# A change to a kernel

A Trainium2 kernel in Tile. Each change is traced through the code before it is run; then its result is given, and at the end why.

## The inputs

From the reference program:

~~~python
D_MODEL = 1024
BATCH = 1
SEQ = 2048
DEPTH = 1
N_Q_HEADS = 16
N_KV_HEADS = 2
HEAD_DIM = 64
Q_GROUP = N_Q_HEADS // N_KV_HEADS
ATTN_WIDTH = N_Q_HEADS * HEAD_DIM
KV_WIDTH = N_KV_HEADS * HEAD_DIM
WINDOW = 128
BLOCK = 128
NEG_INF = -1e30
NUM_BUCKETS = 32
MAX_DISTANCE = 128
POOL_WINDOWS = (2, 4, 8, 16)
N_POOL_GROUPS = 4
POOL_WIDTH = D_MODEL
POOL_GROUP_WIDTH = POOL_WIDTH // N_POOL_GROUPS
DEEPNORM_ALPHA = (2 * DEPTH) ** 0.25
DEEPNORM_BETA = (8 * DEPTH) ** -0.25
LN_EPS = 1e-5
SPLITS = (ATTN_WIDTH, KV_WIDTH, KV_WIDTH, ATTN_WIDTH, POOL_WIDTH, POOL_WIDTH, D_MODEL, D_MODEL)
IN_WIDTH = sum(SPLITS)
kernel_name = "hybrid_swa_sink_pool_deepnorm_adaln"
_drawn_inputs = setup_inputs
def setup_inputs(seed: int = 0) -> dict:
    key = jax.random.key(seed)
    ks = jax.random.split(key, 16)
    f32 = jnp.float32
    n = lambda k, shape: jax.random.normal(k, shape, f32)
    return {
        "x": n(ks[0], (BATCH, SEQ, D_MODEL)),
        "c": n(ks[1], (BATCH, D_MODEL)),
        "rel_bias": 0.5 * n(ks[2], (NUM_BUCKETS, N_Q_HEADS)),
        "w_ada": 0.1 * D_MODEL ** -0.5 * n(ks[3], (DEPTH, D_MODEL, 3 * D_MODEL)),
        "b_ada": 0.01 * n(ks[4], (DEPTH, 3 * D_MODEL)),
        "w_in": D_MODEL ** -0.5 * n(ks[5], (DEPTH, D_MODEL, IN_WIDTH)),
        "sinks": n(ks[6], (DEPTH, N_Q_HEADS)),
        "w_pool_mix": POOL_GROUP_WIDTH ** -0.5 * n(ks[7], (DEPTH, N_POOL_GROUPS, POOL_GROUP_WIDTH, POOL_GROUP_WIDTH)),
        "pool_scale": 1.0 + 0.1 * n(ks[8], (DEPTH, POOL_WIDTH)),
        "w_attn_proj": DEEPNORM_BETA * ATTN_WIDTH ** -0.5 * n(ks[9], (DEPTH, ATTN_WIDTH, D_MODEL)),
        "w_pool_proj": DEEPNORM_BETA * POOL_WIDTH ** -0.5 * n(ks[10], (DEPTH, POOL_WIDTH, D_MODEL)),
        "w_out": DEEPNORM_BETA * D_MODEL ** -0.5 * n(ks[11], (DEPTH, D_MODEL, D_MODEL)),
        "ln_gain": 1.0 + 0.02 * n(ks[12], (DEPTH, D_MODEL)),
        "ln_bias": 0.02 * n(ks[13], (DEPTH, D_MODEL)),
    }
def setup_inputs(seed=0):
    import zlib
    import numpy as np
    out = dict(_drawn_inputs(seed))
    spreads = {}
    factors = {'c': 4.439,
     'rel_bias': 8.0,
     'w_ada': 4.447,
     'b_ada': 8.0,
     'sinks': 8.0,
     'pool_scale': 7.063,
     'w_attn_proj': 3.191,
     'ln_gain': 2.89,
     'ln_bias': 2.747}
    for name, (base, spread) in spreads.items():
        noise = np.random.default_rng([zlib.crc32(name.encode()), seed]).standard_normal(out[name].shape)
        drawn = base * np.exp(spread * noise) if base else spread * noise
        out[name] = __import__('jax').numpy.asarray(drawn.astype(out[name].dtype))
    for name, factor in factors.items():
        out[name] = (out[name] * factor).astype(out[name].dtype)
    return out
~~~

## The kernel

This version passes the check below. Parts that the changes do not touch are left out, as marked.

~~~python
import math
from contextlib import ExitStack
from itertools import cycle
import numpy as np
import concourse.bass as bass
import concourse.tile as tile
from concourse import mybir
from concourse.masks import make_identity
from concourse._compat import with_exitstack
F32 = mybir.dt.float32
F32R = mybir.dt.float32r
AF = mybir.ActivationFunctionType
# ... lines 13 to 15 left out
P = 128
D = 1024
S = 2048
KT = D // P
CH = 512
# ... lines 21 to 23 left out
HD = 64
# ... lines 25 to 30 left out
POOL_W = (2, 4, 8, 16)
# ... lines 32 to 71 left out
):
    nc = tc.nc
    pe, act, dve, pool, sp = (Ordered(tc, e) for e in (nc.tensor, nc.scalar, nc.vector, nc.gpsimd, nc.sync))
    dp = ctx.enter_context(tc.tile_pool(name="dp", bufs=1, space=DRAM))
    cp = ctx.enter_context(tc.tile_pool(name="cp", bufs=1))
    ps = ctx.enter_context(tc.tile_pool(name="ps", bufs=1, space=PSUM))
    wp = ctx.enter_context(tc.tile_pool(name="wp", bufs=1))
# ... lines 79 to 84 left out
    psc = cp.tile([P, KT], F32, name="psc")
    carry = cp.tile([P, KT, 16], F32, name="carry")
# ... lines 87 to 89 left out
    own = cp.tile([P, 2, P], mybir.dt.int8, name="own")
    mask = cp.tile([P, P], F32, name="mask")
    wmix_d = dp.tile([KT, P, KT, P], F32, name="wmix_d")
# ... lines 93 to 100 left out
    gate_d = dp.tile([KT, P], F32, name="gate_d")
    set_names = ("B11", "T1", "T2", "B21", "T3", "B22", "T4", "B12")
    KEPT = ("T1", "T2", "T3", "B22")
    def set_store(name):
        return {n: dp.tile([2, P, 2, CH], F32, name=f"{name}_{n}") for n in set_names}
# ... lines 106 to 108 left out
    pin_d = [set_store(f"pin{s}") for s in range(2)]
    gates_d = {n: dp.tile([2, KT, 2, P, CH], F32, name=f"{n}_d") for n in ("ag", "pg", "ma", "mp")}
    wide_d = dp.tile([KT, 2, P, CH], F32, name="wide_d")
    y_d = dp.tile([2, KT, 2, P, CH], F32, name="y_d")
    def cols(t, n):
        return t[:, n * CH : (n + 1) * CH]
    def as32(ap):
        return ap.bitcast(F32)
    def low(engine, dst, src, hi):
        engine.tensor_tensor(dst, src, as32(hi), ALU.subtract)
    def mm(*args, **kw):
        pe.matmul(*args, **kw)
    def mm3(acc, whi, wlo, uhi, ulo, start, stop, **kw):
        mm(acc, whi, uhi, start=start, stop=False, **kw)
        mm(acc, whi, ulo, start=False, stop=False, **kw)
        mm(acc, wlo, uhi, start=False, stop=stop, **kw)
    stage_ps = []
    def bank(tag="mm"):
        if tag == "mm":
            return ps.tile([P, CH], F32, tag=tag, bufs=4, name=tag)
        pl, bufs = stage_ps[-1]
        return pl.tile([P, CH], F32, tag=tag, bufs=bufs[tag], name=tag)
    class Pools:
        def __init__(self, name, lg=2, pt=1, pv=1, **bufs):
            self.name, self.bufs, self.turns = name, bufs, {}
            self.banks = {"lg": lg, "pt": pt, "pv": pv}
        def __enter__(self):
            self.stack = ExitStack()
            self.t = self.stack.enter_context(tc.tile_pool(name=self.name, bufs=1, reuse_waits="tile"))
            banks = tc.tile_pool(name=f"{self.name}_ps", bufs=1, space=PSUM, reuse_waits="tile")
# ... lines 139 to 142 left out
        def weights(self):
            return wp.tile([P, 4, CH], F32, tag="W", bufs=2, name="W")
        def last(self, own):
            return (self.t if own else wp).tile([P, CH], F32, tag="A22", bufs=2, name="A22")
        def split(self):
            return wp.tile([P, D], F32R, tag="wset", bufs=4, name="w_set")
        def turn_of(self, ring):
            return next(self.turns[ring]) if ring in self.turns else None
        def spare(self, dt=F32, ring="spare"):
            room = self.turn_of(ring)
            if room is not None:
                return room
            return self.t.tile([P, D], dt, tag="spare", bufs=self.bufs["spare"], name="spare")
        def c(self, name="c", dt=F32, tag="c"):
            return self.t.tile([P, CH], dt, tag=tag, bufs=self.bufs[tag], name=name)
        def p(self, name):
            return self.c(name, tag="p")
    def split_set(name, i, src, n=1, eng=None):
# ... lines 161 to 170 left out
    def sums_to(ph, store, i, load, work=None, eng=pool):
# ... lines 172 to 174 left out
        def fetch():
            b.extend((ph.spare(), ph.spare()))
            b.reverse()
            for r in (1, 0):
                load(b[r], r)
        def sub(out, a, c):
            return lambda: eng.tensor_tensor(x(*out), x(*a), x(*c), ALU.subtract)
# ... lines 182 to 186 left out
        at = 7.5 if work else 4
# ... lines 188 to 196 left out
        for at, name, z in puts:
            todo.append((at, lambda name=name, z=z: put(sp, store, name, i, x(*z))))
        return sorted(todo, key=lambda t: t[0])
    def load_raw(store, i):
        def load(x, r):
            for c in range(2):
                sp.dma_start(cols(x, c), store[(("B11", "B12"), ("B21", "B22"))[r][c]][i // 2, :, i % 2, :])
        return load
    class Quad:
        def __init__(self, srcs, consume, ahead=None):
            self.srcs, self.consume, self.ahead = srcs, consume, ahead
        def load(self, ph, own, q=nc.sync, e=nc.gpsimd):
            self.w, self.a22 = ph.weights(), ph.last(own)
# ... lines 210 to 225 left out
        def sum1(self, e):
            e.tensor_tensor(self.w[:, 1, :], self.w[:, 2, :], self.a22, ALU.add)
        def mid(self, e=nc.gpsimd):
            x = self.w
            e.tensor_tensor(x[:, 1, :], x[:, 1, :], x[:, 0, :], ALU.subtract)
            e.tensor_tensor(x[:, 2, :], x[:, 0, :], x[:, 2, :], ALU.subtract)
        def late(self, e=nc.gpsimd):
            x = self.w
            e.tensor_tensor(x[:, 3, :], x[:, 3, :], x[:, 1, :], ALU.subtract)
# ... lines 235 to 244 left out
    def halves(hi, lo):
# ... lines 246 to 248 left out
    def pair_split(ph, raw, a=nc.scalar, d=nc.vector):
        hi, lo = ph.split(), ph.split()
        a.copy(by_two(hi), raw)
        low(d, by_two(lo), raw, by_two(hi))
        return halves(hi, lo)
    def half_split(ph, raw):
        s = ph.split()
        hi, lo = s[:, 0:CH], s[:, CH:]
        nc.scalar.copy(hi, raw)
        low(nc.vector, lo, raw, hi)
        return hi, lo
    def product(acc, w, name, first=False, i0=0, i1=4):
        t = sets[name]
        hi, lo = w
        for n, (part, u) in enumerate(((hi, 0), (hi, 1), (lo, 0))):
            for i in range(i0, i1):
                mm(
                    acc,
# ... lines 267 to 283 left out
    def back(ph, grp, opened, nxt, own, tick):
# ... lines 285 to 289 left out
        for q, (a, b, c, w, *copy) in zip(grp, opened):
# ... lines 291 to 300 left out
            else:
# ... lines 302 to 306 left out
                nc.vector.tensor_tensor(c, c, u2, ALU.add)
                nc.scalar.copy(p5, b)
            tick()
            if len(copy) < 2:
                (dve if q.ahead else nc.vector).tensor_tensor(b, c, p5, ALU.add)
# ... lines 312 to 317 left out
        def ask(q):
            defer(1, lambda: q.load(ph, own, nc.sync, None))
# ... lines 320 to 324 left out
        def with_t3(x):
# ... lines 326 to 328 left out
            (dve if q.ahead else nc.vector).tensor_tensor(p5, c, p5, ALU.add)
# ... lines 330 to 340 left out
        if grp[0].ahead:
            third(1)
            with_b22(0, lambda: lasts.extend(half_split(ph, q.a22) for q in grp))
# ... lines 344 to 348 left out
        for q, b, c, p5 in st:
            product(c, lasts.pop(0) if lasts else half_split(ph, q.a22), "T4")
# ... lines 351 to 358 left out
    def finish_pairs(ph, grp, opened, tick):
# ... lines 360 to 365 left out
        def begin(x):
            q, (a, b, _, _) = grp[x], opened[x]
# ... lines 368 to 374 left out
        for x, q in enumerate(grp):
# ... lines 376 to 379 left out
            nc.vector.tensor_tensor(b, c, p5, ALU.add)
# ... lines 381 to 385 left out
            nc.vector.tensor_tensor(p5, c, p5, ALU.add)
# ... lines 387 to 403 left out
    def ring(ph, groups, opened, hooks, nxt, after, by_pairs=False):
# ... lines 405 to 413 left out
        for gi, grp in enumerate(groups):
            pos[:] = [gi, 0]
            own = gi % 2 == 0 and gi + 1 < len(groups)
# ... lines 417 to 419 left out
            back(ph, grp, opened, (groups + [nxt])[gi + 1], own, tick)
# ... lines 421 to 426 left out
    def steps(hooks, groups, start, todo):
        sizes = [5 * len(g) + 2 * len(n) for g, n in zip(groups, groups[1:] + [[]])]
        for offset, f in todo:
# ... lines 430 to 436 left out
        (9, "B21", 1), (11, "T3", 0), (12, "T3", 1), (14, "B22", 0), (15, "B22", 1), (17, "T4", 0), (18, "T4", 1),
    )
    SPLIT_AT = (2, 3, 4, 5, 8, 9, 11, 12, 13, 14, 15, 16, 17, 18)
    FETCH_AT = {"B11": -2, "T1": -1, "T2": 3, "B21": 8, "T3": 10, "B22": 12, "T4": 13}
    def set_steps(ph, store):
        todo = []
        def raw(name, half):
            return as32(sets[name][:, 2 * half : 2 * half + 2, 1, :])
        def fetch(name, half):
            sp.dma_start(raw(name, half), store[name][half])
        def split(name, half):
            t = sets[name][:, 2 * half : 2 * half + 2]
            act.copy(t[:, :, 0, :], raw(name, half))
            low(dve, t[:, :, 1, :], raw(name, half), t[:, :, 0, :])
        for at, (_, name, half) in zip(SPLIT_AT, PLAN):
            todo.append((FETCH_AT[name], lambda n=name, h=half: fetch(n, h)))
            todo.append((at, lambda n=name, h=half: split(n, h)))
        return sorted(todo, key=lambda t: t[0])
    def planned(hooks, ph, store, last, pending={}, groups=()):
        if last:
            pending["steps"] = set_steps(ph, store)
        for p, f in pending["steps"]:
            if (p < 14) == last:
                at = (-1, p) if last else (0, p - 14)
                if p < 0:
                    at = (-2, 14 + p) if len(groups) > 1 else (-1, 0)
                hooks.setdefault(at, []).append(f)
        return hooks
    def kv_quad(s):
        vts = []
        def consume(ph, mi, t, src):
            if mi == 0:
                if t == 0:
                    place_kv(ph)
                    if s:
                        v_last.append(ph.c("vl"))
                        sp.dma_start(v_last[0][:, 0:P], v_last_d)
                take_k(ph, s, t, src)
            else:
                vt = ph.c("vt")
                nc.scalar.copy(vt, src)
                vts.append((t, vt))
        def turn(ph, i):
# ... lines 480 to 495 stand in the diff
        return Quad((mix_row(m), mix_row(m + 1)), None)
    def raw_mix_quad(m):
        def consume(ph, mi, t, src):
            x = ph.c("sig")
            nc.scalar.copy(x, src)
            if t:
                nc.scalar.copy(carry[:, m + mi, :], x[:, CH - 16 :])
            defer(2, lambda: sp.dma_start(wide_d[m + mi, t], x))
        return Quad((mix_row(m), mix_row(m + 1)), consume)
    def mix_row(m):
        return wmix_d[m].rearrange("p k d -> p (k d)")
    def gate_quad(s, name, base, m, kind):
        def consume(ph, mi, t, src):
            g = ph.c("sig")
            if kind:
                nc.scalar.activation(g, src, AF.Silu)
                if kind == "scaled":
                    nc.vector.tensor_scalar(g, g, psc[:, m + mi : m + mi + 1], None, ALU.mult)
            else:
                nc.scalar.copy(g, src)
            defer(2, lambda: sp.dma_start(gates_d[name][s, m + mi, t], g))
        return Quad((win[base + m], win[base + m + 1]), consume)
    def wide(ph, i):
        return ph.t.tile([P, D], F32, tag=f"wide{i}", bufs=1, name=f"wide{i}")
    def gates_ahead(name, s, m, raw):
        g = {}
        def ahead(ph, turn):
            for mi, t in (((0, 0), (1, 1)), ((0, 1), (1, 0)))[turn]:
                x = g[mi, t] = ph.c("g")
                sp.dma_start(x, gates_d[name][s, m + mi, t])
                if raw:
                    wait = {(0, 0): 2, (1, 1): 3, (0, 1): 2, (1, 0): 4}[mi, t]
                    defer(wait, lambda x=x: nc.scalar.activation(x, x, AF.Sigmoid))
        return g, ahead
    unused = []
    def use_up(left=0):
        while len(unused) > left:
            unused.pop(0)()
    def two_behind(use):
        def consume(ph, mi, t, src):
            use_up(1)
            unused.append(lambda: use(ph, mi, t, src))
        return consume
    def attn_quad(s, m):
        g, ahead = gates_ahead("ma", s, m, True)
        def consume(ph, mi, t, src):
            k = m + mi
            if k not in ta:
                ta[k] = wide(ph, k)
            dve.tensor_tensor(ta[k][:, t * CH : (t + 1) * CH], src, g.pop((mi, t)), ALU.mult)
        return Quad((wap[m], wap[m + 1]), two_behind(consume), ahead)
    def pool_quad(s, m):
        gates, ahead = gates_ahead("mp", s, m, True)
        def consume(ph, mi, t, src):
            g = gates.pop((mi, t))
            dve.tensor_tensor(g, src, g, ALU.mult)
            dst = ta[m + mi][:, t * CH : (t + 1) * CH]
            dve.tensor_tensor(dst, g, dst, ALU.add)
            defer(1, lambda: sp.dma_start(y_d[s, m + mi, t], dst))
# ... lines 555 to 560 left out
    def norm_row(ph, row, z):
        def small(name):
            return ph.t.tile([P, 1], F32, tag=name, bufs=2, name=name)
        total, mean, down, rs = (small(x) for x in ("total", "mean", "down", "rs"))
        def sums():
            act.activation(z, z, AF.Copy, accum_out=total)
        def squares():
            dve.tensor_scalar(mean, total, 1.0 / D, None, ALU.mult)
            dve.tensor_scalar(down, total, -1.0 / D, None, ALU.mult)
            act.activation(ph.spare(), z, AF.Square, bias=down, accum_out=rs)
        def power():
            dve.tensor_scalar(rs, rs, 1.0 / D, EPS, ALU.mult, ALU.add)
            pool.tensor_tensor(rs, rs, mhalf, ALU.pow)
            dve.scalar_tensor_tensor(z, z, mean, vec["gain"], ALU.subtract, ALU.mult)
        def scale():
            dve.scalar_tensor_tensor(z, z, rs, vec["lnb"], ALU.mult, ALU.add)
# ... lines 577 to 579 left out
        if row < 12:
            for at, f in ((1, sums), (2, squares), (3, power), (4, scale), (6, store)):
# ... lines 582 to 584 left out
        for at, f in ((1, squares), (2, power), (3, scale), (3, store)):
# ... lines 586 to 588 left out
    def last_norm(row, z):
        st, mv, rs = (carry[:, row - 12, a:b] for a, b in ((0, 12), (12, 14), (14, 15)))
        nc.vector.bn_aggr(mv, st)
        nc.vector.tensor_scalar(rs, mv[:, 1:2], EPS, None, ALU.add)
        nc.gpsimd.tensor_tensor(rs, rs, mhalf, ALU.pow)
        nc.vector.scalar_tensor_tensor(z, z, mv[:, 0:1], vec["gain"], ALU.subtract, ALU.mult)
# ... lines 595 to 597 left out
        for row, z, rs in ending[::-1]:
            for n, q in enumerate((nc.sync, nc.scalar)):
                zn = cols(z, n)
                nc.vector.scalar_tensor_tensor(zn, zn, rs, cols(vec["lnb"], n), ALU.mult, ALU.add)
# ... lines 602 to 605 left out
    def out_quad(k):
        def consume(ph, mi, n, src):
            row = k + mi
# ... lines 609 to 611 left out
            nc.vector.scalar_tensor_tensor(zn, zn, ALPHA, src, ALU.mult, ALU.add)
# ... lines 613 to 621 left out
    def turn_v(ph, s, t, vt):
# ... lines 623 to 627 left out
        nc.gpsimd.tensor_tensor(steps[:, 1:], whole[:, 1:], whole[:, 0 : NB - 1], ALU.subtract)
        if v_last:
            last = v_last[0][:, 0:P].rearrange("p (a d) -> p a d", a=2)
            nc.gpsimd.tensor_tensor(steps[:, 0], whole[:, 0], last, ALU.subtract)
# ... lines 632 to 640 left out
        for full, src, stored, first in ((vv, vtp, v_d, 1), (take_dv(t), steps, dv_d, 0)):
            blocks = slice(first + NB * t, first + NB * (t + 1))
            to = slice(NB * t, NB * (t + 1))
            for kv in range(2):
                dst = ph.c("v1", F32R).rearrange("p (b d) -> p b d", b=NB) if kv else full[:, blocks]
                nc.scalar.copy(dst[:, :, 0:HD], src[:, :, kv, :])
                low(nc.vector, dst[:, :, HD:], src[:, :, kv, :], dst[:, :, 0:HD])
                if kv:
                    sp.dma_start(stored[s, :, to], as32(dst))
                elif s == 0 and t == 1 and first:
                    sp.dma_start(v_end_d, as32(dst[:, NB - 1]))
# ... lines 652 to 656 left out
    def take_k(ph, s, t, kp):
        c0 = P + t * CH
        for kv in range(2):
            rows = slice(kv * HD, kv * HD + HD)
            dst = kvp.tile([P, 2, CH], F32R, tag="dv", name="k1") if kv else kk[:, :, c0 : c0 + CH]
            for half in (kv, 1 - kv):
                to = slice(half * HD, half * HD + HD)
                nc.scalar.copy(dst[to, 0, :], kp[rows, :])
                low(nc.vector, dst[to, 1, :], kp[rows, :], dst[rows, 0, :])
            if kv:
                sp.dma_start(k_d[s, :, :, c0 : c0 + CH], as32(dst))
            elif s == 0 and t == 1:
                sp.dma_start(k_end_d, as32(dst[:, :, CH - P :]))
    def load_kv(s):
        if s:
            sp.dma_start(as32(kk[:, :, 0:P]), k_end_d)
            sp.dma_start(as32(vv[:, 0]), v_end_d)
    def bias_rows():
        room = cp.tile([P, 4 * D], F32, tag="set_T2", name="head_T2")
        rel, et = room[0:HEADS, 0:BUCKETS], room[0:HEADS, D : D + ET]
        act.dma_start(rel, relT)
        bk = buckets()
        for b in range(BUCKETS):
# ... lines 680 to 685 left out
            pool.tensor_scalar(
                et[:, lo_t : hi_t + 1], rel[:, b : b + 1].to_broadcast([HEADS, n]), -1.0, None, ALU.mult
# ... lines 688 to 692 left out
    def attention(ph, s, fills, post, opened):
        tp = ph.t
        run_due(True)
        quads = [q for _, _, q in fills] + post
        K = len(fills)
        wanted = {f[:2] for f in plans[1][1]}
        def ld(name, src, bufs):
            x = tp.tile([P, CH], F32, tag=name, bufs=bufs, name=name)
            sp.dma_start(x, src)
            return x
        def bias_tile(j):
            bt = tp.tile([P, 2, P], F32, tag="bt", bufs=2, name="bt")
            e_src = e_rep[:, 2 * j : 2 * j + 2, :]
            sp.dma_start(bt, bass.AP(e_src.tensor, e_src.offset + P - 1, [[HEADS * ET - 1, P], [ET, 2], [1, P]]))
            return bt
        now_n, coming = [0], []
        def later(n, f):
            coming.append((max(n, now_n[0]), len(coming), f))
        def run_coming(every=False):
            ready = sorted((x for x in coming if every or x[0] <= now_n[0]), key=lambda x: x[:2])
            for x in ready:
                coming.remove(x)
            for x in ready:
                x[2]()
        def pool_tile():
            return tp.tile([P, 16 + CH], F32, tag="vb", bufs=2, name="vb")
        def pool_input(m, acc):
            vb = pool_tile()
            act.copy(vb[:, 16:], acc)
            act.copy(vb[:, 0:16], carry[:, m, :])
            act.copy(carry[:, m, :], acc[:, CH - 16 :])
            return vb
        def pool_sums(m, first_tokens, vb, cur=None, k=1, w_end=None):
            g = m // 2
            w = POOL_W[g]
            cur = cur or vb
            while k < (w_end or w):
                last = 2 * k == w
                lo_t = 16 - (w - 2 * k)
                if last:
                    nx = tp.tile([P, CH], F32, tag="fin", bufs=2, name="fin")
                    dst = nx
                else:
                    nx = tp.tile([P, 16 + CH], F32, tag=f"nxt{k % 3}", bufs=1, name="nxt")
                    dst = nx[:, lo_t:]
                pool.tensor_tensor(dst, cur[:, lo_t:], cur[:, lo_t - k : 16 + CH - k], ALU.add)
                cur, k = nx, 2 * k
# ... lines 740 to 764 stand in the diff
            if n == now_n[0]:
                first()
            else:
                later(n, first)
        def take_wide(n, m, t):
            x = []
            def load():
                vb = pool_tile()
                sp.dma_start(vb[:, 16:], wide_d[m, t])
                if t:
# ... lines 775 to 799 stand in the diff
            kind, m, _ = fills[x]
            if kind == "mix":
# ... lines 802 to 809 stand in the diff
                take_gate(kind, m + mi, t, src, kept)
        seq = []
        for x in range(K):
            seq += [(x, "T2"), (x, "B21"), (x, "T3"), (x, "B22"), (x + 1, "B11"), (x, "T4"), (x + 1, "T1")]
        seq += [(K + 1, "B11"), (K + 1, "T1")]
        splits = {}
        for i in range(len(seq)):
            lead = 2 if seq[i] == (K + 1, "B11") else 3
            splits.setdefault(i - lead, []).append(i)
        made, st = {}, {0: [*opened[0][:2], None, None]}
        on_dve = set()
        for x, (kind, m, _) in enumerate(fills):
            if kind == "mix" and POOL_W[m // 2] >= 8:
                on_dve |= {(x, "T3"), (x, "T4"), (x + 1, "T2"), (x + 1, "T3")}
        stores = {}
        def split(i):
            x, name = seq[i]
            q = quads[x]
            again = 0 < x < K and s == 1 and fills[x][:2] in kept
            if name == "B11" and x > 1 and not again:
                q.sum1(pool)
            w = ph.split()
            hi, lo = made[i] = w[:, 0:CH], w[:, CH:]
            if again and name in KEPT:
                sp.dma_start(as32(w), kept[fills[x][:2]][name])
                return
            if 0 < x < K and s == 0 and name in KEPT and fills[x][:2] in wanted:
                d = kept.setdefault(fills[x][:2], {})[name] = dp.tile([P, D], F32, name=f"kept_{x}_{name}")
                stores[max(i - 1, 0)] = lambda: sp.dma_start(d, as32(w))
            act.copy(hi, q.block(name))
            low(dve if name == "T1" or (x, name) in on_dve else pool, lo, q.block(name), hi)
            if name == "T1":
                q.mid(pool)
            elif name == "B21" and not again:
                q.late(pool)
        def begun(i):
            x, name = seq[i]
            if i in stores:
                stores.pop(i)()
            if name == "T1":
                st[x][1] = bank()
                if x < K:
                    later(free_b[0], lambda: seed(x))
                    if free_b[0] < now_n[0]:
                        run_coming()
            if name == "B11":
                st[x] = [bank(), None, None, None]
                if x + 1 < K and s and fills[x + 1][:2] in kept:
                    quads[x + 1].load_raw(ph)
                elif x < K:
                    quads[x + 1].load(ph, False, sp, None)
            if (x, name) == (K - 1, "B22"):
                quads[K + 1].load(ph, False, sp, None)
# ... lines 863 to 867 left out
        def ended(i):
# ... lines 869 to 872 left out
            if name == "T1":
                p5 = st[x][3] = tp.tile([P, CH], F32, tag="p5", bufs=2, name="p5")
# ... lines 875 to 883 left out
        def close():
            while closing:
                x, name = closing.pop()
                _, b, c, p5 = st[x]
                dve.tensor_tensor(b if name == "T2" else p5, c, p5, ALU.add)
        def filling():
            for i, (x, name) in enumerate(seq):
# ... lines 891 to 893 left out
                w = made.pop(i)
                acc = st[x][{"B11": 0, "B21": 0, "T1": 1, "B22": 1}.get(name, 2)]
                for k in range(4):
                    product(acc, w, name, name in ("B11", "T1"), k, k + 1)
# ... lines 898 to 909 left out
                        kk[:, hl, b * P + k0 : (b + 2) * P],
                        start=hl == 0,
                        stop=hl == 1,
                    )
            return lg, k0
        def own_turned(out, x):
            m = mask.rearrange("p (a b q) -> p a b q", a=1, b=1).to_broadcast([P, 2, 2, P])
            dve.tensor_tensor(out, as32(x), m, ALU.mult)
        def turn_mms(L):
            pt = bank("pt")[:, 0 : 2 * P].rearrange("p (h q) -> p h q", h=2)
            for h in range(2):
                pe.transpose(pt[:, h, :], L[:, h, 0:P], ident)
            return pt
        def value_mms(pv, b, px, pm):
            todo = [(x[:, u], m[:, b]) for x, m in ((px, dv if pm is None else vv), (pm, dv)) if x is not None for u in range(2)]
            for n, (x, m) in enumerate(todo):
                mm(pv, m, x, start=n == 0, stop=n == len(todo) - 1)
        def o_part(o, bb, h):
            return o[h * HD : (h + 1) * HD, bb * P : (bb + 2) * P].rearrange("p (u q) -> p u q", u=2)
        def copy_parts(o, bb, pv):
            for h in range(2):
                act.copy(o_part(o, bb, h), pv[(1 - h) * HD : (2 - h) * HD, :, h, :])
        def add_parts(o, bb, pv):
            for h in range(2):
                to = o_part(o, bb, h)
                dve.tensor_tensor(to, pv[h * HD : (h + 1) * HD, :, h, :], to, ALU.add)
        N = KT * 2 * NB
        U = 2 * NB
        load_kv(s)
        bts = {0: bias_tile(0)}
        for i in (-3, -2):
            for j in splits.get(i, ()):
                split(j)
        seed(0)
        act.activation(warm, mhalf, AF.Exp)
        p5 = st[0][3] = tp.tile([P, CH], F32, tag="p5", bufs=2, name="p5")
        act.copy(p5, st[0][1])
        for j in splits.get(-1, ()):
            split(j)
        def sums_between(n0, i):
            for offset, f in [(0, rooms), *sums_to(ph, ain_d[s], i, load_raw(ain_d[s], i), eng=dve)]:
                later(n0 + math.ceil(offset / 2), f)
        def rooms():
# ... lines 953 to 960 stand in the diff
        total, done = 4 * len(seq), 0
        for n in range(N + 3):
            now_n[0] = n
            j, t, b = n // U, n // NB % 2, n % NB
            if n < N:
                lgs[n] = score_mms(j, n % U, b, qs[j, t])
            pt = None
            if n - 2 in Ls:
                L, k0 = Ls.pop(n - 2)
                pt = turn_mms(L)
            if n - 3 in pend:
                if n % 2:
                    pair = bank("pv").rearrange("p (u h q) -> p u h q", u=2, h=2)
                pvs[n - 3] = pair
                value_mms(pair[:, (n - 3) % 2], (n - 3) % U, *pend.pop(n - 3))
            if n - 1 in exps:
                sm = exps[n - 1][2]
                dve.reciprocal(sm, sm)
            close()
            if n - 3 in pvs:
                pv = pvs.pop(n - 3)
                jj, tt, bb = (n - 3) // U, (n - 3) // NB % 2, (n - 3) % NB
                if bb == 0:
                    outs[jj, tt] = tp.tile([P, CH], F32, tag="o", bufs=2, name="o")
                if bb == 1:
                    ags[jj, tt] = ld("ag", gates_d["ag"][s, jj, tt], 1)
                if bb % 2:
                    pend_o[n - 3] = outs[jj, tt], bb - 1, pv
            if n - 1 in exps:
                E, e0, sm = exps[n - 1]
                for h in range(2):
                    act.activation(E[:, h, 0:P], E[:, h, 0:P], AF.Copy, scale=sm[:, h : h + 1])
            if pt is not None:
                px = tp.tile([P, 2, 2, P], F32R, tag="pth", bufs=1, name="px")
                act.copy(px[:, 0], pt)
            if n - 3 in pend_o:
                copy_parts(*pend_o[n - 3])
            if n < N:
                lg, c0 = lgs.pop(n)
                L = tp.tile([P, 2, P + 4], F32, tag="L", bufs=3, name="L")
                nm = tp.tile([P, 2], F32, tag="nm", bufs=4, name="nm")
                sm = tp.tile([P, 2], F32, tag="sm", bufs=4, name="sm")
                act.copy(L[:, :, P], nsink[:, 2 * j : 2 * j + 2])
                if c0:
                    dve.memset(lg[:, :, 0:P], BIG)
                dve.copy_predicated(lg[:, :, 0:P], own, lg[:, :, P:])
                for h in range(2):
                    dve.tensor_tensor_reduce(
# ... lines 1009 to 1013 left out
                        ALU.add,
# ... lines 1015 to 1017 left out
                    act.activation(
# ... lines 1019 to 1022 left out
                        scale=-1.0,
# ... lines 1024 to 1026 left out
            if pt is not None:
                low(dve, px[:, 1], pt, px[:, 0])
                pm = None
                if not k0:
                    pm = tp.tile([P, 2, 2, P], F32R, tag="ptl", bufs=1, name="pm")
                    own_turned(pm, px)
                pend[n - 2] = px, pm
            if n - 3 in pend_o:
                add_parts(*pend_o.pop(n - 3))
            if n - 1 in exps:
                E, e0, sm = exps.pop(n - 1)
# ... lines 1038 to 1042 left out
            if n % U == 2 and j + 1 < KT:
                bts[j + 1] = bias_tile(j + 1)
            for x in [x for x in outs if n == x[0] * U + x[1] * NB + NB + 2]:
                o = outs.pop(x)
                pool.tensor_tensor(o, o, ags.pop(x), ALU.mult)
                later(n + 2, lambda x=x, o=o: keep_raw(ain_d[s], *x, o))
            if n == 28:
                if s:
                    sp.dma_start(as32(kk[:, :, 0:P]), k_d[0, :, :, 2 * CH :])
                sp.dma_start(as32(kk[:, :, P : P + CH]), k_d[s, :, :, P : P + CH])
            if n == 31:
                sp.dma_start(as32(kk[:, :, P + CH :]), k_d[s, :, :, P + CH :])
                if s:
                    sp.dma_start(as32(vv[:, 0]), v_d[0, :, 2 * NB - 1])
                sp.dma_start(as32(vv[:, 1 : 1 + NB]), v_d[s, :, 0:NB])
                sp.dma_start(as32(dv[:, 0:NB]), dv_d[s, :, 0:NB])
            if n == 34:
                sp.dma_start(as32(vv[:, 1 + NB :]), v_d[s, :, NB:])
                sp.dma_start(as32(dv[:, NB:]), dv_d[s, :, NB:])
        for _ in fill:
# ... lines 1063 to 1070 left out
    nc.gpsimd.memset(own, 1)
    nc.gpsimd.affine_select(
        out=own, in_=own, compare_op=ALU.is_ge, fill=0.0, base=0, pattern=[[0, 2], [-1, P]], channel_multiplier=1
# ... lines 1074 to 1080 left out
    for g, w in enumerate(POOL_W):
# ... lines 1082 to 1085 left out
    def fold_parts(ph, g):
# ... lines 1087 to 1093 left out
        def split(half):
            if half == 0:
                for n in ("mhi", "mlo"):
                    m.append(ph.t.tile([P, CH], F32R, tag="mix", bufs=2, name=n))
# ... lines 1098 to 1103 left out
        def fold(half):
            mhi, mlo = m
            hi, lo = w
            for i in range(0, 4, 2):
                acc = bank("pt" if i else "pv").rearrange("p (e c) -> p e c", e=2)
                accs.append((4 * half + i, acc))
                for e in range(2):
                    for ct in range(2):
                        a0 = ct * CH + (i + e) * P
                        cols = slice(ct * 256, (ct + 1) * 256)
                        mm3(acc[:, e], hi[:, a0 : a0 + P], lo[:, a0 : a0 + P], mhi[:, cols], mlo[:, cols], ct == 0, ct == 1)
        def keep():
            for k, acc in accs:
                st = ph.c("st").rearrange("p (m e d) -> p m e d", m=2, e=2)
                act.copy(st.rearrange("p m e d -> p e m d"), acc.rearrange("p e (m d) -> p e m d", m=2))
# ... lines 1119 to 1130 left out
    def modulate(u, k):
        act.activation(u, u, AF.Identity, bias=mod[:, k : k + 1], scale=mod[:, KT + k : KT + k + 1])
    def gate_quads(s):
        kv, turn = kv_quad(s)
        g = {}
        for name, base, kind in (("ag", TAG, "silu"), ("pg", TPG, "scaled"), ("ma", TMA, "raw"), ("mp", TMP, "raw")):
            for m in range(0, KT, 2):
# ... lines 1138 to 1140 left out
        ring_groups = [row("ag", 0, 2), row("ag", 4, 6), row("pg", 0, 2), [kv, q_quad(0)], row("pg", 4, 6)]
        x = {n: [mk(m) for m in range(0, KT, 2)] for n, mk in (("mix", mix_quad), ("q", q_quad))}
# ... lines 1143 to 1152 left out
    def gate_modulation(ph, m, cb):
        wa = []
        def fetch():
            wa.append(ph.spare(ring="gate"))
            sp.dma_start(wa[0], wada[m])
        def work():
            dve.tensor_tensor_reduce(
                wa[0], wa[0], cb, 1.0, mod[:, m : m + 1], ALU.mult, ALU.add, mod[:, m : m + 1]
            )
        return (0, fetch), (3, work)
    def head(ph, plan0):
        ct = ph.t.tile([P, KT], F32, tag="ct", bufs=1, name="ct")
        sg = ph.t.tile([P, KT], F32, tag="sg", bufs=1, name="sg")
        cb = ph.t.tile([P, D], F32, tag="cb", bufs=1, name="cb")
# ... lines 1167 to 1180 left out
        dve.tensor_scalar(mod[:, KT:], mod[:, KT:], 1.0, None, ALU.add)
        xs, ts, sums, starts = {}, {}, {}, []
        def load(k):
            for w, m in zip(ws[k], (k, KT + k)):
                sp.dma_start(w, (wadat if m < KT else wada)[m])
# ... lines 1186 to 1196 left out
        def pe_modulation(k):
            sums[k] = bank(("pv", "pt")[k % 2])
            for i in range(KT):
                mm(sums[k][:, 0:WIDE], ws[k][0][:, i * P : (i + 1) * P], ct[:, i : i + 1].to_broadcast([P, WIDE]), start=i == 0, stop=i == KT - 1)
        def scales(k):
            m = KT + k
            w = ws[k][1]
            dve.tensor_tensor_reduce(w, w, cb, 1.0, mod[:, m : m + 1], ALU.mult, ALU.add, mod[:, m : m + 1])
        def shifts(k):
            dve.tensor_tensor(mod[:, k : k + 1], mod[:, k : k + 1], sums[k][:, 0:1], ALU.add)
        def modulate_x(k):
            for x in xs[k][: 1 if k < 4 else 2]:
                act.activation(x, x, AF.Identity, bias=mod[:, k : k + 1], scale=mod[:, KT + k : KT + k + 1])
        def minus(dst, a, b):
            dve.tensor_tensor(dst, a, b, ALU.subtract)
# ... lines 1212 to 1218 left out
        def t1_parts(k):
            hi, lo = sets["T1"][:, k, 0, :], sets["T1"][:, k, 1, :]
            scale = mod[:, KT + k : KT + k + 1]
            act.activation(hi, ts[k], AF.Copy, scale=scale)
            dve.scalar_tensor_tensor(lo, ts[k], scale, as32(hi), ALU.mult, ALU.subtract)
            act.activation(sg[:, k : k + 1], scale, AF.Copy, scale=-1.0)
        def t2_sum(k):
            t = ts[k - 4]
            dve.scalar_tensor_tensor(t, t, sg[:, k - 4 : k - 3], xs[k][1], ALU.mult, ALU.add)
# ... lines 1228 to 1235 left out
        def products(x, i):
            w, (a, b, _, _) = starts[x], opened[x]
# ... lines 1238 to 1248 left out
        def second_lows(x, c, hi, lo):
            low(dve, by_two(lo), grp[x].second(), by_two(hi))
            opened[x][2:] = c, halves(hi, lo)[::-1]
# ... lines 1252 to 1255 left out
        def more(x, i):
            a, _, c, w = opened[x]
            product(c, w[1], "T2", False, i, i + 1)
            product(a, w[0], "B21", False, i, i + 1)
        for k in range(KT):
            load(k)
            if k < 2:
                grp[k].load(ph, False, sp, None)
# ... lines 1264 to 1282 left out
        for acc in cs:
            clear(acc)
# ... lines 1285 to 1346 left out
        dve.tensor_tensor(opened[0][1], opened[0][2], opened[0][4], ALU.add)
# ... lines 1348 to 1357 left out
        def rest_t4():
            dve.tensor_scalar(nsink, nsink, -1.0, None, ALU.mult)
# ... lines 1360 to 1367 left out
    def first_phase(ph, plan0, opened, cb, rest):
        groups, fills, _, turn = plan0
# ... lines 1370 to 1375 left out
        for j in range(KT):
# ... lines 1377 to 1387 left out
        for i in range(8):
            steps(hooks, groups, 6 + 4 * i, gate_modulation(ph, 2 * KT + i, cb))
        at(3, 0, lambda: ph.turns.clear())
        at(0, 4, lambda: groups[0][1].late(dve))
        for n, f in zip((4, 6), rest):
            at(0, n, f)
        opened_by = [q for _, _, q in fills[:2]]
        return ring(ph, groups, opened, hooks, opened_by, lambda tick: [front(ph, opened_by[0], tick)])
    def second_phase(ph, opened, post, plan1):
        groups, fills, _, turn = plan1
        cb = ph.t.tile([P, D], F32, tag="cb", bufs=1, name="cb")
# ... lines 1399 to 1406 left out
        for raw, i in ((ain_d[0], 3), *((pin_d[0], i) for i in range(2))):
            side.append(sums_to(ph, raw, i, load_raw(raw, i)))
        for i in range(4):
            ks = (i, 4 + i)
            side.append(sums_to(
# ... lines 1412 to 1415 left out
                lambda x, r: dve.tensor_tensor(x, x, cb, ALU.mult),
            ))
        ahead, hooks = hooks, {}
        for start, todo in zip((14, 18, 22, 26, 30, 35, 43), side):
# ... lines 1420 to 1430 left out
        opened_by = [q for _, _, q in fills[:2]]
# ... lines 1432 to 1435 left out
    kept = {}
    kk = vv = dv = None
    def rooms_of(name, dt=F32):
        q = [kvp.tile([P, D], dt, tag=f"qs{i // 2}{i % 2}", name=f"{name}_qs{i}") for i in range(4)]
# ... lines 1440 to 1447 left out
    def qs_tile(mi, t):
        return kvp.tile([P, 2, CH], F32R, tag=f"qs{mi}{t}", name=f"qs{mi}{t}")
# ... lines 1450 to 1452 left out
    kvp = kv_stack.enter_context(tc.tile_pool(name="kvp", bufs=1))
# ... lines 1454 to 1457 left out
    with Pools("g0", spare=2, p=2, c=5) as ph:
# ... lines 1459 to 1462 left out
        ph.turns["gate"] = cycle([cols2(v, 0)])
        ph.turns["spare"] = cycle([None, None, *(as32(x) for x in kq[2:])])
# ... lines 1465 to 1475 left out
    with Pools("mix", spare=4, p=2, c=8) as ph:
        for k in range(4, KT):
            ta[k] = wide(ph, k)
        phases = [([plans[1][2]], None)]
        for s in range(2):
            phases.append((pairs(lambda m, s=s: attn_quad(s, m)), ain_d[s]))
            phases.append((pairs(lambda m, s=s: pool_quad(s, m)), pin_d[s]))
        outs = [out_quad(k) for k in range(0, S // P, 2)]
        phases.append(([outs[i : i + 2] for i in range(0, 8, 2)], wo_d))
        every = [(i, gi) for i, (groups, _) in enumerate(phases) for gi in range(len(groups))]
        sides = [{} for _ in phases]
        jobs = [(0, pin_d[0], 2), (4, pin_d[0], 3), (15, ain_d[1], 3), *((25 + 14 * i, pin_d[1], i) for i in range(4))]
        for start, raw, i in jobs:
            for offset, f in sums_to(ph, raw, i, load_raw(raw, i)):
# ... lines 1490 to 1516 left out
def kernel(**inputs):
# ... lines 1518 to 1523 left out
    def m_tiles(w, order=range(KT)):
        return w.reshape(KT, P, -1, P)[list(order)].transpose(2, 1, 0, 3).reshape(-1, P, D)
    by_halves = (0, 2, 4, 6, 1, 3, 5, 7)
    pin = 2 * D + 2 * P
    laid = {
        "xt": x.reshape(2, 2, CH, KT, P).transpose(0, 3, 4, 1, 2).reshape(2, KT, P, 2 * CH),
        "xr": x,
        "c": a["c"][0],
        "ccol": a["c"][0].reshape(KT, P).T,
# ... lines 1533 to 1540 left out
        "pscale": a["pool_scale"][0].reshape(KT, P).T,
        "wap": m_tiles(a["w_attn_proj"][0], by_halves),
        "wpp": m_tiles(a["w_pool_proj"][0], by_halves),
        "wout": a["w_out"][0].reshape(KT, P, 2, CH).transpose(0, 2, 1, 3),
# ... lines 1545 to 1558 left out
~~~

## The check

Each version is built for the chip and then run in the instruction-level simulator with its race detector on. The run must end, and the outputs must be finite and agree with the reference within bounds. A version can fail by a data race, a semaphore race, a deadlock, NaN or inf, wrong values, a read of memory that it has not written, or a refusal by the build. The simulator fills memory that was never written with NaN and refuses most reads of bytes that still belong to an earlier tile. Tile gives a tile its slot at its first write; tiles of one tag take their slots in the order in which the code first writes them, while other ready work may be reordered; a deadlock over slots is found when the kernel is built.

## Change 1, to the kernel above

~~~diff
--- before.py
+++ after.py
@@ -480,16 +480,20 @@
             turn_v(ph, s, *sorted(vts, key=lambda v: v[0])[i])
         return Quad((win[TK], win[TV]), consume), turn
     qs = {}
+    def q_high(x, src, h, a):
+        r = h * HD
+        a.activation(x[r : r + HD, h, :], src[r : r + HD, :], AF.Copy, scale=-0.125)
+    def q_low(x, src, h, d):
+        r, o = h * HD, (1 - h) * HD
+        d.scalar_tensor_tensor(
+            x[o : o + HD, h, :], src[r : r + HD, :], -0.125, as32(x[r : r + HD, h, :]), ALU.mult, ALU.subtract
+        )
     def take_q(m, t, src, a=nc.scalar, d=nc.vector):
         x = qs[m, t] = qs_tile(m % 2, t)
         for h in range(2):
-            r = h * HD
-            a.activation(x[r : r + HD, h, :], src[r : r + HD, :], AF.Copy, scale=-0.125)
+            q_high(x, src, h, a)
         for h in range(2):
-            r, o = h * HD, (1 - h) * HD
-            d.scalar_tensor_tensor(
-                x[o : o + HD, h, :], src[r : r + HD, :], -0.125, as32(x[r : r + HD, h, :]), ALU.mult, ALU.subtract
-            )
+            q_low(x, src, h, d)
     def q_quad(m):
         return Quad((win[TQ + m], win[TQ + m + 1]), lambda ph, mi, t, src: take_q(m + mi, t, src))
     def mix_quad(m):
@@ -740,25 +744,30 @@
             if first_tokens and k == w:
                 pool.tensor_tensor(cur[:, 0:16], cur[:, 0:16], fix[:, g, :], ALU.mult)
             return cur, vb[:, 16:]
-        pool_free, free_b = [-9, -9], [0]
+        pool_free, free_b, taken = [-9, -9], [0], set()
         def keep_raw(store, m, t, x):
             put(sp, store, (("B11", "B12"), ("B21", "B22"))[m % 2][t], m // 2, x)
         def take_p(m, t, acc):
             n = max(now_n[0], pool_free[1] + 1, pool_free[0] + 3)
             pool_free[:] = pool_free[1], n
             own = (m % 2, t) == (0, 1)
-            wait = 2 if own or POOL_W[m // 2] >= 8 else 1
+            acc_in_psum = t == 0
+            wait = 3 if POOL_W[m // 2] >= 8 and m % 2 == t == 1 else 2
             x = []
             def first():
-                x.append(ld("pg", gates_d["pg"][s, m, t], 2))
                 x.extend(pool_sums(m, s == 0 and t == 0, pool_input(m, acc)))
+            def gate():
+                x.append(ld("pg", gates_d["pg"][s, m, t], 3))
             def second():
-                pg, p, copied = x
+                p, copied, pg = x
                 dve.scalar_tensor_tensor(
                     p, p, 1.0 / POOL_W[m // 2], copied if own else acc, ALU.mult, ALU.subtract
                 )
-                pool.tensor_tensor(p, p, pg, ALU.mult)
-                later(n + wait + 1, lambda: keep_raw(pin_d[s], m, t, p))
+                pool.tensor_tensor(pg, p, pg, ALU.mult)
+                later(n + wait + 1, lambda: keep_raw(pin_d[s], m, t, pg))
+            if t == 1 and not acc_in_psum:
+                taken.add(n + wait)
+            later(n + wait - 1, gate)
             later(n + wait, second)
             if own:
                 free_b[0] = n
@@ -775,25 +784,29 @@
                     sp.dma_start(vb[:, 0:16], wide_d[m, 0, :, CH - 16 :])
                 else:
                     pool.memset(vb[:, 0:16], 0.0)
-                x.extend((vb, ld("pg", gates_d["pg"][0, m, t], 2)))
+                x.append(vb)
+            def gate():
+                x.append(ld("pg", gates_d["pg"][0, m, t], 3))
             def first():
                 pool_free[:] = pool_free[1], now_n[0]
                 x.append(pool_sums(m, t == 0, x[0], w_end=4)[0])
             def rest():
                 x.extend(pool_sums(m, t == 0, x[0], x.pop(), 4))
             def second():
-                _, pg, p, copied = x
+                _, p, copied, pg = x
                 dve.scalar_tensor_tensor(p, p, 1.0 / POOL_W[m // 2], copied, ALU.mult, ALU.subtract)
-                pool.tensor_tensor(p, p, pg, ALU.mult)
-            later(n - 1, load)
+                pool.tensor_tensor(pg, p, pg, ALU.mult)
+            taken.add(n + 3)
+            later(n - 2, load)
+            later(n + 2, gate)
             later(n, first)
             later(n + 1, rest)
             later(n + 3, second)
-            later(n + 4, lambda: keep_raw(pin_d[0], m, t, x[2]))
+            later(n + 4, lambda: keep_raw(pin_d[0], m, t, x[3]))
         def take_gate(name, m, t, src, kept):
             x = src
             if not kept:
-                x = tp.tile([P, CH], F32, tag="raw", bufs=1, name="raw")
+                x = tp.tile([P, CH], F32, tag="pg", bufs=3, name="raw")
                 act.copy(x, src)
             later(now_n[0], lambda: sp.dma_start(gates_d[name][s, m, t], x))
         def take(x, mi, t, src, kept=False):
@@ -802,8 +815,21 @@
                 take_p(m + mi, t, src)
             elif kind == "q":
                 n = 8 * (m - 2 + mi) + NB * t + NB - 1
-                if kept and n > now_n[0]:
-                    later(n, lambda: take_q(m + mi, t, src, act, dve))
+                if kept:
+                    n = max(n, now_n[0] + 1)
+                    def room():
+                        qs[m + mi, t] = qs_tile((m + mi) % 2, t)
+                    later(n, room)
+                    halves = [0, 1]
+                    def next_half():
+                        if now_n[0] not in taken:
+                            taken.add(now_n[0])
+                            h = halves.pop(0)
+                            q_high(qs[m + mi, t], src, h, act)
+                            q_low(qs[m + mi, t], src, h, dve)
+                        if halves:
+                            later(now_n[0] + 1, next_half)
+                    later(n, next_half)
                 else:
                     take_q(m + mi, t, src, act, dve)
             else:
@@ -953,8 +979,9 @@
             ph.turns["spare"] = iter([kvp.tile([P, D], F32, tag=f"qs0{t}", name=f"room{t}") for t in range(2)])
         for i, n0 in enumerate((39, 55, 61)):
             sums_between(n0, i)
+            taken.update(range(n0 + 2, n0 + 6))
         if s:
-            for n, x in zip((8, 11, 14, 24, 27, 41, 45, 48), ((m, t) for m in range(4, KT) for t in range(2))):
+            for n, x in zip((8, 11, 14, 23, 25, 28, 45, 47), ((m, t) for m in range(4, KT) for t in range(2))):
                 take_wide(n, *x)
         fill = filling()
         lgs, exps, Ls, pvs, outs, ags, pend, pend_o = {}, {}, {}, {}, {}, {}, {}, {}
~~~

### Trace

1. Hunks in order.
   - `take_q` is split into `q_high` and `q_low`, with the same operands on the `qs` tile `[P, 2, CH]`.
   - `taken = set()` is added.
   - In `take_p`, `wait` becomes 2, or 3 when `POOL_W[m // 2] >= 8 and m % 2 == t == 1`. The `pg` load moves from `first` to `gate` at n+wait-1, tag `pg` goes from 2 to 3 slots, and the product lands in `pg` instead of `p` (tag `fin`).
   - In `take_wide`, `load` moves from n-1 to n-2, `gate` is at n+2, and the list indices change.
   - In `take_gate`, the `raw` tile moves to tag `pg`.
   - In `take`, kept q tiles get `room` and two `next_half` steps.
   - The `taken` ranges are filled in, and the starts become 8, 11, 14, 23, 25, 28, 45, 47.

2. Are the helpers equal to the old body? For h=0, `q_high` writes rows 0:64 of `x[:, 0]`, and `q_low` writes rows 64:128 of `x[:, 0]`, reading `as32(x[0:64, 0])`. For h=1 the rows swap. No half reads what the other writes, so running h=0 completely and then h=1 changes no value. All four regions are written once both halves have run.

3. Does the list in `take_p` unpack correctly? `first` extends x with (cur, vb[:,16:]) at n. `gate` appends at n+wait-1, which is at least n+1. `second` runs at n+wait and unpacks `p, copied, pg`. The key `(max(n, now_n[0]), len(coming), f)` puts the step first, so three distinct steps keep this order, also under `every=True`.

4. `take_wide` indices: `load` gives [vb]. `first` gives [vb, cur]. In `rest`, `x[0]` is evaluated before `x.pop()`, and the extend gives [vb, p, copied]. `gate` at n+2 gives [vb, p, copied, pg]. `second` at n+3 unpacks those four, and `x[3]` at n+4 is `pg`. Every name is filled before it is read.

5. Is `pool.tensor_tensor(pg, p, pg, ALU.mult)` legal? All operands are SBUF F32 `[P, CH]` tiles and none is in PSUM. Output and second input overlap exactly, elementwise, as output and first input did before. The store now reads `pg`, whose write precedes it.

6. `vb` has 2 slots. For n=8, 11, 14 the loads are at 6, 9, 12 and the last reads at 11, 14, 17. The third load at 12 follows the release at 11. For 23, 25, 28 the loads are at 21, 23, 26 and the last reads at 26, 28, 31. The load at 26 needs the slot whose reader, `second` of n=23, is also at 26. Both were registered in one uninterrupted loop, so `len(coming)` rises and `second` comes first. For 45 and 47 the loads are at 43 and 45, with no third. These entries are consistent among themselves.

7. Can a `take_p` fall between 23 and 28, while both `vb` slots are held? Its `act.copy(vb[:, 16:], acc)` would then wait on a later `dve` read. The fills' order and the step at which each product ends are in omitted lines. The old starts also had such intervals (26 to 27, 10 to 11). The interval is wider now, and nothing printed places a mix fill in it.

8. `fin` has 2 slots. Wide: 23 uses 24 to 26, 25 uses 26 to 28, 28 uses 29 to 31, so at most two are live. In `take_p`, starts are bounded by `pool_free[1] + 1, pool_free[0] + 3`, for example n0, n0+1, n0+3. With wait 2 the first tile's `second` is at n0+2, before the third start. With wait 3, `second` of an odd row with t=1 is at n0+3, the very step in which a third `first` may write `fin`. If that `first` is traced earlier in the step, `pool` would wait on its own later multiply. The order within the step depends on where `run_coming` is called and on `len(coming)`, which also shrinks. This is possible, not established.

9. `mm` has 4 banks. With wait 2 for narrow windows, `acc` is read one step later than before. The wide windows already used wait 2 on the same banks. The new wait of 3 applies only to (1,1). That result comes from `close`, which writes `p5` in SBUF (tag `p5`, 2 slots), so no bank is held longer for wide windows. The next-but-one `p5` is made after T1 of quad x+2. T3 of x is ten products before it in `seq`, so one more step fits.

10. Kept q: `take_gate` DMAs a kept src directly, and DMA has no route to PSUM as the Trainium skill's PSUM page states. A kept src is therefore SBUF, the `p5` result (mi=1, t=1). For m=2, 4, 6, n is 15, 31, 47. `room` at 15 names the tile for j=3, t=1. The last score on `qs[1, 1]` is n=15, issued at the top of that step. The first score on `qs[3, 1]` is n=28.

11. Do the halves finish in time? If free, they run at 15 and 16. In s=1, 31 is taken (28+3), so 32 and 33. For 47, 48 and 50 are taken by wide entries, so 47 and 49 if the product has ended before 47. Entries from `take_p` with t=1 may shift these by a step or so, while use comes 13 steps after n. The range 41 to 44 adds at most four. `max(n, now_n[0] + 1)` covers a late product. No score can see a half-filled tile in these cases.

12. Does `next_half` loop within one step? It re-registers at now+1, which `x[0] <= now_n[0]` rejects until the step advances. `halves` shadows the outer function only inside `take`, which does not call it.

13. `pg` has 3 slots. Starts n0, n0+1, n0+3 with wait 2 give gates at +1, +2, +4 and stores traced at +3, +4, +6, so two are live. Wide gates are at 25, 27, 30 and stores at 27, 29, 32. That leaves a slot for `raw`, whose DMA is queued at its own step. One slot of `raw` already sufficed for these copies. Space: one `raw` slot goes and one `pg` slot comes, both 2 KiB, so the total is unchanged.

14. Weighing: names, values and operand rules hold. The remaining danger is a slot deadlock over `fin` (step 8) or `vb` (step 7), which needs an order that the printed lines do not show. The riskiest new access is `second` at n+3 against the next `fin` write. `pool_free[0] + 3` separates them only to the same step. For the kept q tiles, `max(n, now_n[0] + 1)` and the 13-step margin cover the fill before the first score. The forecast is a pass, with deadlock as the main alternative.

Verdict before the run: it passes the check (chance of passing: 62 in 100).

### Result

The version passed the check. It also gave the right result on a Trainium2 chip.

## Why change 1 passed

A near version deadlocked:

~~~text
DeadlockException: Deadlock detected!
Tile pg_2643 (needed by I-2644, InstDMACopy from kernel.py::48) is waiting for a slot of tag 'pg' (without tag= or offset=, a tile's tag is its name) of pool 'a0' (bufs=2); all of that tag's slots are held by pg_2510, pg_2560.
Tile lg_2781 (needed by I-2782, InstMatmult from kernel.py::48) is waiting for a slot of tag 'lg' (without tag= or offset=, a tile's tag is its name) of pool 'a0_ps' (bufs=1); all of that tag's slots are held by lg_2712.
If the tiles on a line above must be live at the same time, raise bufs= for their tag or give some of them another tag.
  line 1560, in kernel: with _tile.TileContext(nc) as tc:
~~~

From that version to this one (the hunks that bear on the fault; 6 others are left out):

~~~diff
--- before.py
+++ after.py
@@ -748,10 +752,11 @@
             pool_free[:] = pool_free[1], n
             own = (m % 2, t) == (0, 1)
-            wait = 2 if own or POOL_W[m // 2] >= 8 else 1
+            acc_in_psum = t == 0
+            wait = 3 if POOL_W[m // 2] >= 8 and m % 2 == t == 1 else 2
             x = []
             def first():
                 x.extend(pool_sums(m, s == 0 and t == 0, pool_input(m, acc)))
             def gate():
-                x.append(ld("pg", gates_d["pg"][s, m, t], 2))
+                x.append(ld("pg", gates_d["pg"][s, m, t], 3))
             def second():
                 p, copied, pg = x
@@ -780,5 +787,5 @@
                 x.append(vb)
             def gate():
-                x.append(ld("pg", gates_d["pg"][0, m, t], 2))
+                x.append(ld("pg", gates_d["pg"][0, m, t], 3))
             def first():
                 pool_free[:] = pool_free[1], now_n[0]
@@ -799,5 +807,5 @@
             x = src
             if not kept:
-                x = tp.tile([P, CH], F32, tag="raw", bufs=1, name="raw")
+                x = tp.tile([P, CH], F32, tag="pg", bufs=3, name="raw")
                 act.copy(x, src)
             later(now_n[0], lambda: sp.dma_start(gates_d[name][s, m, t], x))
~~~

The easiest place to break is the lifetime of tag `pg`. Each gate tile of `take_p` is first written by an `sp` load in `gate` at `n + wait - 1`, and is held until `keep_raw` stores it, also on `sp`, at `n + wait + 1`. The line that gives it room is `gate` with `ld("pg", gates_d["pg"][s, m, t], 3)`, and the same count in `take_wide`.

The near version has bufs 2 there, and its message names exactly that: `pg_2643`, needed by DMA copy I-2644, waits while `pg_2510` and `pg_2560` hold both slots. If the load stands before the releasing store on the ordered `sp`, neither moves. `lg_2781` behind `lg_2712` is likely a consequence; the message does not name the engines' cycle.

The near waits make this reachable. An own tile starting at n0 (wait 2) and a narrow one at n0+1 (wait 1) both load at n0+1 and store at n0+3, the step at which a third narrow tile starting at n0+3 loads. With wait 2 those loads fall at n0+1, n0+2, n0+4 and the first store at n0+3. Which fills met is not printed, and which edit alone suffices is not run. `take_gate` now shares the tag as `raw`, and the third slot covers that too. The rule, a slot is released only after its tile's last access, here the store's read, is inferred; the message says only which tiles hold the slots.

The trace in hindsight. Step 13 decided it: two live `pg` tiles at wait 2, with a third slot left for `raw`. It did not count wait 3: a start at n0 then loads at n0+2 and stores at n0+4.

False: step 9, "T3 of x is ten products before it in `seq`". T3 of x is index 7x+2 and T1 of x+2 is index 7x+13, eleven apart; the margin stands.

Steps 7, 8, 9 and 10 lean on left-out lines: the fill order, where `run_coming` is called, what `close` receives, and which results are kept. The pass settles the `fin` and `vb` deadlock doubts of steps 7 and 8 for this version: neither occurs.

To carry over. When a load, an in-place result and its store share one tag and one ordered DMA queue, list first write and last store per tile for every wait value, and check that no load needing a slot is traced before the store that frees it. Recount when another tile, here `raw`, joins the tag.
